# A change to a kernel

A Trainium2 kernel in Tile. Each change is traced through the code before it is run; then its result is given, and at the end why.

## The inputs

From the reference program:

~~~python
D_MODEL = 1024
BATCH = 1
SEQ = 256
DEPTH = 2
GRID_W = 64
CTX_LEN = 256
EPS = 1e-6
CONV_WIDTH = 512
CONV_K = 3
DA_HEADS = 4
DA_HEAD_DIM = 64
DA_V_DIM = 2 * DA_HEAD_DIM
DA_WIDTH = DA_HEADS * DA_V_DIM
EVEN_IN = 3 * CONV_WIDTH + 3 * DA_WIDTH
EVEN_MIX = CONV_WIDTH + DA_WIDTH
Q_BLOCK = 128
ROPE_BASE = 10000.0
LRU_WIDTH = 1024
LRU_BLOCKS = 8
LRU_BLOCK = LRU_WIDTH // LRU_BLOCKS
LRU_CONV_K = 4
LRU_C = 8.0
N_GROUPS = 4
EXPERTS_PER_GROUP = 4
N_EXPERTS = N_GROUPS * EXPERTS_PER_GROUP
D_EXPERT = 512
TOP_K = 2
N_EVEN = (DEPTH + 1) // 2
N_ODD = DEPTH // 2
kernel_name = "hybrid_conv_diffattn_rglru_hmoe_dit"
~~~

The reference program's inputs, by name, type and shape:

~~~text
x: float32 [1, 256, 1024]
c: float32 [1, 1024]
ctx: float32 [1, 256, 1024]
c_ctx: float32 [1024]
ada_w: float32 [2, 1024, 6144]
ada_b: float32 [2, 6144]
norm_mix: float32 [2, 1024]
norm_ffn: float32 [2, 1024]
ev_w_in: float32 [1, 1024, 3072]
ev_conv_w: float32 [1, 3, 512]
ev_conv_b: float32 [1, 512]
ev_q_norm: float32 [1, 64]
ev_k_norm: float32 [1, 64]
ev_lam_q1: float32 [1, 64]
ev_lam_k1: float32 [1, 64]
ev_lam_q2: float32 [1, 64]
ev_lam_k2: float32 [1, 64]
ev_sub_norm: float32 [1, 128]
ev_w_out: float32 [1, 1024, 1024]
od_w_in: float32 [1, 1024, 2048]
od_conv_w: float32 [1, 2, 4, 1024]
od_conv_b: float32 [1, 2, 1024]
od_w_a: float32 [1, 2, 8, 128, 128]
od_b_a: float32 [1, 2, 1024]
od_w_x: float32 [1, 2, 8, 128, 128]
od_b_x: float32 [1, 2, 1024]
od_lam: float32 [1, 2, 1024]
od_w_out: float32 [1, 1024, 1024]
moe_w_grp: float32 [2, 1024, 4]
moe_b_grp: float32 [2, 4]
moe_w_rt: float32 [2, 1024, 4, 4]
moe_b_rt: float32 [2, 4, 4]
moe_w_gate: float32 [2, 16, 1024, 512]
moe_w_up: float32 [2, 16, 1024, 512]
moe_w_down: float32 [2, 16, 512, 1024]
~~~

## The kernel

This version passes the check below. Parts that the changes do not touch are left out, as marked.

~~~python
import math
from collections import deque
from contextlib import ExitStack, nullcontext
import concourse.bass as bass
import concourse.tile as tile
from concourse import mybir
from concourse._compat import with_exitstack
F = mybir.dt.float32
R = mybir.dt.float32r
BF = mybir.dt.bfloat16
I32 = mybir.dt.int32
AF = mybir.ActivationFunctionType
ALU = mybir.AluOpType
AX = mybir.AxisListType.X
D = 1024
KD = 8
NT = 4
NU = 22
NP = 9
EPS = 1e-6
NE = 16
NL = 2
CAP0 = 128
CAP1 = 64
BIG = 4096
HEADS = 4
HD = 64
LAM0 = 0.8 - 0.6 * math.exp(-0.3 * 0)
@with_exitstack
def backbone(ctx: ExitStack, tc: tile.TileContext, a: dict, out: bass.AP):
    nc = tc.nc
    V, S, G, T = nc.vector, nc.scalar, nc.gpsimd, nc.tensor
    cst = ctx.enter_context(tc.tile_pool(name="cst", bufs=1))
    ps = ctx.enter_context(tc.tile_pool(name="ps", bufs=1, space=bass.MemoryType.PSUM))
    dr = ctx.enter_context(tc.tile_pool(name="dr", bufs=1, space=bass.MemoryType.DRAM))
    def view(t, shape, dt=F):
        n = math.prod(shape[1:])
        if dt != F:
            t = t.bitcast(dt)
        t = t[0:shape[0], 0:n]
        if len(shape) > 2:
            names = "abcd"[:len(shape) - 1]
            t = t.rearrange(f"p ({' '.join(names)}) -> p {' '.join(names)}", **dict(zip(names[1:], shape[2:])))
        return t
    class Ring:
        def __init__(self, pool, name, n, m):
            self.tiles = [pool.tile([128, m], F, name=f"{name}{i}") for i in range(n)]
            self.i = -1
        def next(self, shape, dt=F):
            self.i = (self.i + 1) % len(self.tiles)
            return view(self.tiles[self.i], shape, dt)
    zs_ring = Ring(ps, "bz", 4, 512)
    as_ring = Ring(ps, "ba", 4, 512)
    units = deque(range(NU))
    held = {}
    piece_turn = [0]
    def bank(shape, tag="a"):
        return (zs_ring if tag == "z" else as_ring).next(shape)
    def place(tag, n, shape, name, dt):
        m = n * 4 // mybir.dt.size(dt)
        return view(cst.tile([128, m], dt, name=name, tag=tag, bufs=1), shape)
    def piece(shape, name, dt=F):
        piece_turn[0] = (piece_turn[0] + 1) % NP
        return place(f"piece{piece_turn[0]}", 512, shape, name, dt)
    def unit(shape, name, dt=F):
        i = units.popleft()
        t = place(f"unit{i}", 2048, shape, name, dt)
        held[id(t)] = (t, i)
        return t
    def give(*vs):
        for v in vs:
            units.append(held.pop(id(v))[1])
    smalls = {}
    def small(shape, name, dt=F):
        key = (name, tuple(shape))
        if key not in smalls:
            smalls[key] = cst.tile(shape, dt, name=f"{name}_{len(smalls)}")
        return smalls[key]
    todo = deque()
    loaded = deque()
    ahead = [0]
    def load_ahead(n=None):
        if n is not None:
            ahead[0] = n
        while todo and todo[0] and len(loaded) < ahead[0] and units:
            key, shape, src = todo.popleft()
            w = unit(shape, "w")
            nc.sync.dma_start(w, src)
            loaded.append((key, w))
    def resume(n):
        assert todo.popleft() is None
        load_ahead(n)
    def wtile(key):
        if not loaded:
            load_ahead(1)
        k, w = loaded.popleft()
        assert k == key, (k, key)
        load_ahead()
        return w
    def used(*ws):
        give(*ws)
        load_ahead()
    turn = [0]
    def lo_engine():
        turn[0] += 1
        return G if turn[0] % 6 == 0 else V
    def split(hi, lo, src, eng=None, first=None):
        if first is None:
            S.activation(hi, src, AF.Copy)
        else:
            first.tensor_copy(hi, src)
        (eng or lo_engine()).tensor_sub(lo, src, hi.bitcast(F))
    def split_w(w, **engines):
        p = [unit(list(w.shape), "wsp", R) for _ in range(2)]
        c = w.shape[1] // 2
        for i in range(2):
            split(*[t[:, i * c:(i + 1) * c] for t in p], w[:, i * c:(i + 1) * c], **engines)
        used(w)
        return p
    final = [None]
    def mm3(o, l, r, start, stop):
        T.matmul(o, l[0], r[0], start=start, stop=False)
        T.matmul(o, l[0], r[1], start=False, stop=False)
        final[0] = T.matmul(o, l[1], r[0], start=False, stop=stop)
    def part(t, k):
        return [h[k // 4][:, k % 4] for h in t]
    def tokens_by(actT, key, nb):
        o = [bank([128, 512], "z") for _ in range(nb)]
        for k0 in range(0, KD, 4):
            p = split_w(wtile((*key, k0)))
            for kk in range(4):
                k = k0 + kk
                at = part(actT, k)
                for b in range(nb):
                    mm3(o[b], [t[:, b * 128:(b + 1) * 128] for t in at], [t[:, kk] for t in p], k == 0, k == KD - 1)
            give(*p)
        return o
    def split_cols(w, m, eng=None):
        p = unit([128, 2, KD, 128], "wsp", R)
        for k0 in (0, 4):
            split(p[:, 0, k0:k0 + 4], p[:, 1, k0:k0 + 4], w[:, k0:k0 + 4, m * 128:(m + 1) * 128], eng)
        return p
    def rows_by(actT, key, cols, between=lambda: None):
        w = wtile(key)
        o = None
        for m in range(2):
            p = split_cols(w, m)
            if m == 1:
                used(w)
            if m * cols % 512 == 0:
                o = bank([128, 512], "z")
            r = o[:, m * cols % 512:m * cols % 512 + cols]
            for k in range(KD):
                mm3(r, [p[:, i, k] for i in range(2)], [t[:, 0:cols] for t in part(actT, k)], k == 0, k == KD - 1)
                if k == 3:
                    between()
            give(p)
            between()
            yield r
    evict_turn = [0]
    def evict(dst, src):
        evict_turn[0] += 1
        if evict_turn[0] % 2:
            S.activation(dst, src, AF.Copy)
        else:
            V.tensor_copy(dst, src)
    pi = piece([128, 128], "pi", I32)
    G.iota(pi, pattern=[[1, 128]], base=0, channel_multiplier=-1)
    ident = cst.tile([128, 128], F, name="ident")
    V.tensor_scalar(ident, pi, 0.0, None, op0=ALU.is_equal)
    before = cst.tile([128, 128], BF, name="before")
    V.tensor_scalar(before, pi, 0.0, None, op0=ALU.is_gt)
    ones_bf = cst.tile([128, 128], BF, name="ones_bf")
    V.memset(ones_bf, 1.0)
    io16 = cst.tile([128, 16], F, name="io16")
    G.iota(io16, pattern=[[1, 16]], base=0, channel_multiplier=0, allow_small_or_imprecise_dtypes=True)
    slot0 = cst.tile([128, 128], F, name="slot0")
    G.iota(slot0, pattern=[[1, 128]], base=0, channel_multiplier=0, allow_small_or_imprecise_dtypes=True)
    slot1 = cst.tile([128, 2, 64], F, name="slot1")
    G.iota(slot1, pattern=[[BIG, 2], [1, 64]], base=0, channel_multiplier=0, allow_small_or_imprecise_dtypes=True)
    fld = cst.tile([128, 2, NT, 3], F, name="fld")
    tok = cst.tile([128, NT], F, name="tok")
    G.iota(tok, pattern=[[128, NT]], base=-BIG, channel_multiplier=1, allow_small_or_imprecise_dtypes=True)
    for i in range(2):
        V.tensor_copy(fld[:, i, :, 0], tok)
        V.tensor_scalar(fld[:, i, :, 1], tok, float(512 * i), None, op0=ALU.add)
    xt = {}
    def load_x(s):
        n = ("x", "ctx")[s]
        xt[s] = unit([128, 2, D], "x" + n)
        nc.sync.dma_start(xt[s], a[n].rearrange("o (b p) d -> p (o b) d", p=128))
    def xb(b):
        return xt[b // 2][:, b % 2]
    cT = cst.tile([128, KD, 2], F, name="cT")
    nc.sync.dma_start(cT, a["cT"])
    normT = cst.tile([128, 2, KD], F, name="normT")
    nc.sync.dma_start(normT, a["normT"])
    def w_ada(l, g):
        todo.extend((("ada", l, g, k), [128, 2048], a["ada_w"][l, k * 128:(k + 1) * 128, g * 2048:(g + 1) * 2048])
                    for k in range(KD))
    def w_half(key, src):
        todo.extend(((*key, k0), [128, 4, 512], src[:, k0:k0 + 4]) for k0 in (0, 4))
    def w_rows(key, src):
        todo.append((key, [128, KD, 256], src))
    def w_first(l, es):
        for n in ("wg", "wu"):
            for k0 in (0, 4):
                todo.extend(((n, l, e, k0), [128, 4, 512], a[n][l, e][:, k0:k0 + 4]) for e in es)
    def w_second(l, es):
        for h in range(2):
            todo.extend((("wd", l, e, h), [128, 4, 512], a["wd"][l, e, h]) for e in es)
# ... lines 212 to 239 left out
    for e in range(0, NE, 2):
        if e < NE - 2:
            w_first(1, [e + 2, e + 3])
        w_second(1, [e, e + 1])
    load_ahead(2)
    load_x(0)
    load_ahead(4)
    load_x(1)
    load_ahead(7)
    def constants():
        r = {}
        def load(n, shape, src, t=None):
            r[n] = cst.tile(shape, F, name=n) if t is None else view(t, shape)
            G.dma_start(r[n], src)
        def rows(n, m):
            return bass.AP(tensor=a[n].tensor, offset=a[n].offset, ap=[[0, 128], [1, m]])
        t = unit([128, 8, 256], "ev")
        q = t[:, 4]
        load("rope", [128, 2, 2, HD], a["rope"], t[:, 0])
        load("lamv", [128, 4, HD], rows("lamv", 4 * HD), t[:, 1])
        r["ev"] = t
        load("qkg", [128, 2, HD], rows("qkg", 2 * HD), q)
        load("subT", [128, 1], a["subT"])
        load("ecw", [128, 4, 4], a["ecw"])
        load("ocw", [128, 2, KD, 8], a["ocw"])
        load("wr", [128, 2, KD, 20], a["wr"])
        load("br", [128, 2, 20], rows("br", 40))
        return r
    sT = cst.tile([128, KD, 32], F, name="sT")
    V.memset(sT, 0.0)
    S.activation(sT[:, :, 0:2], cT, AF.Silu)
    scales, rows = {}, {}
    vectors = cst.tile([128, 512], F, name="vectors")
    V.memset(vectors, 0.0)
    def ada(l, g, tag="z"):
        m = bank([128, 512], tag)
        r = vectors
        for s in range(2):
            G.dma_start(r[s::32], a["ada_b"][l, g * 2048:(g + 1) * 2048].rearrange("(j c) -> j c", j=4))
        if g == 2:
            gains = piece([64, 512], "gains")
            V.memset(gains, 0.0)
            for s in range(2):
                G.dma_start(gains[s::32], a["norm_ffn"][l].rearrange("(j c) -> j c", j=2))
        for k in range(KD):
            w = wtile(("ada", l, g, k))
            for j in range(4):
                T.matmul(m[32 * j:32 * j + 32], sT[:, k], w[:, j * 512:(j + 1) * 512],
                         start=(k == 0), stop=(k == KD - 1), tile_position=(0, 32 * j))
            used(w)
            if k < KD - 1:
                yield
        V.tensor_add(r, m, r)
        if g == 2:
            V.scalar_tensor_tensor(r[0:64], r[0:64], 1.0, gains, op0=ALU.add, op1=ALU.mult)
        if g:
            rows[l, g] = dr.tile([2, 4, 512], F, name=f"rows{l}{g}")
            for s in range(2):
                nc.sync.dma_start(rows[l, g][s], r[s::32])
        yield
    def run(steps):
        for _ in steps:
            pass
    def mixer_scales(l):
        p = bank([128, 4, 128])
        for c in range(4):
            T.transpose(p[:, c], vectors[:, c * 128:(c + 1) * 128], ident)
        A = cst.tile([128, 2, KD], F, name=f"A{l}")
        B = cst.tile([128, 2, KD], F, name=f"B{l}")
        for s in range(2):
            for h in range(2):
                V.tensor_copy(B[:, s, 4 * h:4 * h + 4], p[:, :, 32 * h + s])
                V.scalar_tensor_tensor(A[:, s, 4 * h:4 * h + 4], p[:, :, 64 + 32 * h + s], 1.0,
                                       normT[:, l, 4 * h:4 * h + 4], op0=ALU.add, op1=ALU.mult)
        scales[l] = A, B
    def row_tile(t, l, v, s):
        src = rows[l, v // 2][s, 2 * (v % 2):2 * (v % 2) + 2]
        nc.sync.dma_start(t, bass.AP(tensor=src.tensor, offset=src.offset, ap=[[0, 128], [1, D]]))
    def gate_rows(l, v, ns):
        t = unit([128, 2, D], "gates")
        for s in range(ns):
            row_tile(t[:, s], l, v, s)
        return t
    warmed = small([128, 1], "warmed")
    def warm(f, after):
        with tc.issue_after(after.ins):
            S.activation(warmed, ident[:, 0:1], f)
    def rsqrt(dst, ss, n, shape, tag=""):
        v = small(shape, "rs_v" + tag)
        V.tensor_scalar(v, ss, 1.0 / n, EPS, op0=ALU.mult, op1=ALU.add)
        y = small(shape, "rs_y" + tag)
        S.activation(y, v, AF.Sqrt)
        V.reciprocal(y, y)
        t = small(shape, "rs_t" + tag)
        V.tensor_mul(t, y, y)
        V.tensor_mul(t, t, v)
        V.tensor_scalar(t, t, -0.5, 1.5, op0=ALU.mult, op1=ALU.add)
        V.tensor_mul(dst, y, t)
    def normed_T(l, ready=lambda s: None):
        if l == 0:
            tiles = [[unit([128, 4, 512], "hT", R) for _ in range(2)] for _ in range(2)]
            hT = [[[t[:, :, s * 256:(s + 1) * 256] for t in h] for h in tiles] for s in range(2)]
        else:
            tiles = [[unit([128, KD, 256], "hT", R) for _ in range(2)] for _ in range(2)]
            whole = unit([128, KD, 256], "hw")
            hT = [[[t[:, 0:4], t[:, 4:8]] for t in pair] for pair in tiles]
        ss = small([128, NT], "ss")
        AB = scales[l]
        for s in range(2):
            ready(s)
            for b in (2 * s, 2 * s + 1):
                S.activation(piece([128, D], "sq", BF), xb(b), AF.Square, accum_out=ss[:, b:b + 1])
            r = small([128, 2], f"rstd{s}")
            rsqrt(r, ss[:, 2 * s:2 * s + 2], float(D), [128, 2], f"x{s}")
            xn = unit([128, 2, D], "xn")
            for b in range(2):
                V.tensor_scalar(xn[:, b], xb(2 * s + b), r[:, b:b + 1], None, op0=ALU.mult)
            if l == 0 or s == 1:
                give(xt[s])
            for k in range(0, KD, 2):
                p = bank([128, 2, 256])
                for i in range(2):
                    for b in range(2):
                        T.transpose(p[:, i, b * 128:(b + 1) * 128], xn[:, b, (k + i) * 128:(k + i + 1) * 128], ident)
                h = whole[:, k:k + 2] if l and not s else piece([128, 2, 256], "hk")
                A, B = [[t[:, s, k + i:k + i + 1] for i in range(2)] for t in AB]
                V.tensor_scalar(h[:, 0], p[:, 0], A[0], B[0], op0=ALU.mult, op1=ALU.add)
                S.activation(h[:, 1], p[:, 1], AF.Identity, scale=A[1], bias=B[1])
                split(*[t[k // 4][:, k % 4:k % 4 + 2] for t in hT[s]], h)
            give(xn)
        return tiles if l == 0 else (tiles, hT, whole)
    def add_gated(b, h, y, g):
        hs = slice(h * 512, (h + 1) * 512)
        t = piece([128, 512], "gy")
        V.tensor_mul(t, y, g[:, hs])
        V.tensor_add(xb(b)[:, hs], xb(b)[:, hs], t)
    def out_proj(mixT, key, nb, gates):
        for h in range(2):
            ws = [split_w(wtile((key, h, k0))) for k0 in (0, 4)]
            for b in range(nb):
                y = bank([128, 512], "z")
                for k in range(KD):
                    mm3(y, [t[:, b * 128:(b + 1) * 128] for t in part(mixT, k)],
                        [t[:, k % 4] for t in ws[k // 4]], k == 0, k == KD - 1)
                add_gated(b, h, y, gates[:, b // 2])
            give(*ws[0], *ws[1])
    def even_mixer():
        lam = small([128, 4], "lam")
        pr = piece([128, HD], "lpr")
        for i in range(2):
            V.scalar_tensor_tensor(pr, lamv[:, 2 * i], 1.0, lamv[:, 2 * i + 1], op0=ALU.mult, op1=ALU.mult,
                                   accum_out=lam[:, i:i + 1])
        S.activation(lam[:, 0:2], lam[:, 0:2], AF.Exp)
        V.tensor_sub(lam[:, 2:3], lam[:, 0:1], lam[:, 1:2])
        V.tensor_scalar(lam[:, 3:4], lam[:, 2:3], LAM0, -1.0, op0=ALU.add, op1=ALU.mult)
        gs = small([128, 1], "gs")
        V.tensor_scalar(gs, subT, 1.0 - LAM0, None, op0=ALU.mult)
        cg, sg = [view(consts["ev"][:, 2 + i], [128, 2, 2, HD]) for i in range(2)]
        for t in range(2):
            gb = qkg[:, t:t + 1, :].to_broadcast([128, 2, HD])
            V.tensor_mul(cg[:, t], rope[:, 0], gb)
            V.tensor_mul(sg[:, t, :, 0:32], rope[:, 1, :, 0:32], qkg[:, t:t + 1, 32:64].to_broadcast([128, 2, 32]))
            V.tensor_mul(sg[:, t, :, 32:64], rope[:, 1, :, 32:64], qkg[:, t:t + 1, 0:32].to_broadcast([128, 2, 32]))
        load_ahead(5)
        hT = normed_T(0)
        def heads(t, banks):
            raw = unit([128, NT, 512], "raw")
            ss = small([128, NT, 8], "qss")
            for b, p in enumerate(banks):
                S.activation(raw[:, b], p, AF.Copy)
                sq = piece([128, 512], "qsq")
                G.tensor_mul(sq, raw[:, b], raw[:, b])
                V.tensor_reduce(ss[:, b], sq.rearrange("p (g d) -> p g d", d=HD), axis=AX, op=ALU.add)
            r = small([128, NT, 8], "qr")
            rsqrt(r, ss, float(HD), [128, NT, 8], "q")
            for b in range(NT):
                rb = r[:, b, :, None].to_broadcast([128, 8, HD])
                rw = raw[:, b].rearrange("p (g d) -> p g d", d=HD)
                t1 = piece([128, 8, HD], "r1")
                if b < 2:
                    t2 = piece([128, 8, 2, 32], "r2")
                    V.tensor_mul(t1, rw, cg[:, t, b:b + 1].to_broadcast([128, 8, HD]))
                    for i in range(2):
                        G.tensor_mul(t2[:, :, i], rw[:, :, 32 * (1 - i):32 * (2 - i)],
                                     sg[:, t, b][:, None, 32 * i:32 * i + 32].to_broadcast([128, 8, 32]))
                    V.tensor_add(t1, t1, t2.rearrange("p g i d -> p g (i d)"))
                else:
                    G.tensor_mul(t1, rw, qkg[:, t:t + 1].to_broadcast([128, 8, HD]))
                V.tensor_mul(rw, t1, rb)
            return raw
        def headsT(raw):
            tT = unit([128, HEADS, 512], "qT")
            for h in range(HEADS):
                p = bank([128, 512])
                for b in range(NT):
                    T.transpose(p[:, b * 128:(b + 1) * 128], raw[:, b, h * 128:(h + 1) * 128], ident)
                evict(tT[:, h], p)
            give(raw)
            return tT
        qraw = heads(0, tokens_by(hT, ("q",), NT))
        kraw = heads(1, tokens_by(hT, ("k",), NT))
        give(consts["ev"])
        qT = headsT(qraw)
        v = unit([128, NT, 512], "v")
        for b, p in enumerate(tokens_by(hT, ("v",), NT)):
            evict(v[:, b], p)
        kT = headsT(kraw)
        outa = unit([128, 4, 512], "outa")
        ob = unit([128, NT, 512], "ob")
        def scores(h, b):
            nk = 512 if b < 2 else 256
            k0 = 512 - nk
            e = [piece([128, 512], "e") for _ in range(2)]
            mx = small([128, 8], f"mx{(h * NT + b) % 4}")
            sp = [bank([128, 512]) for _ in range(2)]
            for m in range(2):
                T.matmul(sp[m][:, 0:nk], qT[64 * m:64 * m + 64, h, b * 128:(b + 1) * 128],
                         kT[64 * m:64 * m + 64, h, k0:512], start=True, stop=True)
            for m in range(2):
                V.tensor_reduce(mx[:, m:m + 1], sp[m][:, 0:nk], axis=AX, op=ALU.max)
# ... lines 460 to 467 left out
        def values(st):
            h, b, nk, e, mx, (p, o) = st
            k0 = 512 - nk
            for c in range(nk // 128):
                T.transpose(p[:, c * 128:(c + 1) * 128], e[:, c * 128:(c + 1) * 128], ident)
            wT = piece([128, 512], "wT")
            S.activation(wT[:, 0:nk], p[:, 0:nk], AF.Copy)
            for c in range(nk // 128):
                T.matmul(o[:, 0:128], wT[:, c * 128:(c + 1) * 128], v[:, k0 // 128 + c, h * 128:(h + 1) * 128],
                         start=(c == 0), stop=(c == nk // 128 - 1))
            V.tensor_scalar(ob[:, b, h * 128:(h + 1) * 128], o[:, 0:128], mx[:, 6:7], None, op0=ALU.mult)
        def attention():
            st = None
            for h in range(HEADS):
                for b in range(NT):
                    nx = scores(h, b)
                    if st is not None:
                        values(st)
                    st = nx
                    yield
            values(st)
            yield
        att = attention()
        it = (o for i in range(6) for o in rows_by(hT, ("conv", i), 512, lambda: next(att, None)))
        for m in range(4):
            o = next(it)
            cx = piece([128, 512], "cx")
            S.activation(cx, o, AF.Copy)
            o = next(it)
            t = piece([128, 2, 256], "ct")
            V.tensor_mul(t, o.rearrange("p (s n) -> p s n", s=2), cx.rearrange("p (s n) -> p s n", s=2))
            y = piece([128, 2, 256], "cy")
            V.tensor_scalar(y, t, ecw[:, m, 1:2], ecw[:, m, 3:4], op0=ALU.mult, op1=ALU.add)
            V.scalar_tensor_tensor(y[:, :, 1:256], t[:, :, 0:255], ecw[:, m, 0:1], y[:, :, 1:256],
                                   op0=ALU.mult, op1=ALU.add)
            V.scalar_tensor_tensor(y[:, :, 0:255], t[:, :, 1:256], ecw[:, m, 2:3], y[:, :, 0:255],
                                   op0=ALU.mult, op1=ALU.add)
            V.tensor_mul(outa[:, m], next(it), y.rearrange("p s n -> p (s n)"))
            if m in (1, 2):
                run(ada(0, m))
        next(it, None)
        run(ada(1, 0))
        mixer_scales(1)
        run(att)
        give(*hT[0], *hT[1], qT, kT, v)
        mixT = [[unit([128, 4, 512], "mixT", R) for _ in range(2)] for _ in range(2)]
        for m in range(4):
            split(*part(mixT, m), outa[:, m])
        ss = small([128, NT, 4], "oss")
        for b in range(NT):
            sq = piece([128, 512], "osq")
            G.tensor_mul(sq, ob[:, b], ob[:, b])
            V.tensor_reduce(ss[:, b], sq.rearrange("p (g d) -> p g d", d=128), axis=AX, op=ALU.add)
        r = small([128, NT, 4], "orr")
        rsqrt(r, ss, 128.0, [128, NT, 4], "o")
        for b in range(NT):
            o = ob[:, b].rearrange("p (g d) -> p g d", d=128)
            V.tensor_mul(o, o, r[:, b, :, None].to_broadcast([128, 4, 128]))
        for h in range(HEADS):
            p = bank([128, 512])
            for b in range(NT):
                T.transpose(p[:, b * 128:(b + 1) * 128], ob[:, b, h * 128:(h + 1) * 128], ident)
            hi, lo = part(mixT, 4 + h)
            S.activation(hi, p, AF.Copy, scale=gs)
            V.scalar_tensor_tensor(lo, p, gs, hi.bitcast(F), op0=ALU.mult, op1=ALU.subtract)
        give(outa, ob)
        return mixT
    def moe_rows(l, ns):
        AB = []
        for s in range(ns):
            t = unit([128, 2, D], "AB")
            row_tile(t[:, 0], l, 4, s)
            row_tile(t[:, 1], l, 3, s)
            AB.append(t)
        return AB
    def moe_norm(l, nb, AB, fill=lambda: None):
        h2, ts = [], []
        lg = small([128, nb, 20], "lg")
        ss = small([128, NT], "ss2")
        def norm(b):
            if b % 2 == 0:
                ts.append(unit([128, 2, D], "h2"))
            j = piece([128, D], "sq", BF)
            S.activation(j, xb(b), AF.Square, accum_out=ss[:, b:b + 1])
            r = small([128, 1], f"rstd{b}")
            rsqrt(r, ss[:, b:b + 1], float(D), [128, 1], f"m{b}")
            h = ts[b // 2][:, b % 2]
            V.scalar_tensor_tensor(h, xb(b), r, AB[b // 2][:, 0], op0=ALU.mult, op1=ALU.mult)
            V.tensor_add(h, h, AB[b // 2][:, 1])
            h2.append(h)
        def logits(b):
            lp = bank([128, 20])
            for c0 in (0, 4):
                p = bank([128, 4, 128])
                for c in range(4):
                    T.transpose(p[:, c], h2[b][:, (c0 + c) * 128:(c0 + c + 1) * 128], ident)
                hT = piece([128, 4, 128], "h2T")
                evict(hT, p)
                for c in range(4):
                    T.matmul(lp, hT[:, c], wr[:, l, c0 + c], start=(c0 + c == 0), stop=(c0 + c == KD - 1))
            V.tensor_add(lg[:, b], lp, br[:, l])
        for b in range(nb):
            norm(b)
            if b:
                logits(b - 1)
            fill()
        logits(nb - 1)
        give(*AB)
        return h2, ts, lg
    def first_max(e, nb, oh, f, tag):
        m = small([128, nb], "fm_m" + tag)
        V.tensor_reduce(m, e, axis=AX, op=ALU.max)
        V.tensor_tensor(oh, e, m[:, :, None].to_broadcast([128, nb, 4]), op=ALU.is_lt)
        io4 = io16[:, None, 0:4].to_broadcast([128, nb, 4])
        V.scalar_tensor_tensor(oh, oh, 64.0, io4, op0=ALU.mult, op1=ALU.add)
        V.tensor_reduce(f, oh, axis=AX, op=ALU.min)
        V.tensor_tensor(oh, io4, f[:, :, None].to_broadcast([128, nb, 4]), op=ALU.is_equal)
        return m
    def route(nb, lg, cap):
# ... lines 587 to 593 left out
        V.tensor_reduce(psel, gx, axis=AX, op=ALU.add)
# ... lines 595 to 599 left out
        V.tensor_reduce(es, et, axis=AX, op=ALU.add)
# ... lines 601 to 612 left out
        V.tensor_add(Mb, oh[:, 0], oh[:, 1])
        pp = bank([128, nb + 1, 16])
        for b in range(nb + 1):
            for c in range(min(b + 1, nb)):
                T.matmul(pp[:, b], before if c == b else ones_bf, Mb[:, c], start=(c == 0), stop=(c == min(b, nb - 1)))
        pos = small([128, 2, nb], "pos")
        tmp = piece([128, 2, nb, 16], "rtmp")
        V.tensor_mul(tmp, oh, pp[:, None, 0:nb].to_broadcast([128, 2, nb, 16]))
        V.tensor_reduce(pos, tmp, axis=AX, op=ALU.add)
        w = small([128, 2, nb], "wsel")
        d = small([128, nb], "wd")
# ... lines 624 to 626 left out
        V.tensor_scalar(dn, d, 1.0, None, op0=ALU.add)
# ... lines 628 to 631 left out
        V.scalar_tensor_tensor(key, gf[:, None].to_broadcast([128, 2, nb]), 4.0, ef, op0=ALU.mult, op1=ALU.add)
        V.scalar_tensor_tensor(key, key, float(BIG), pos, op0=ALU.mult, op1=ALU.add)
        mc = small([128, 1], "mc")
        V.tensor_reduce(mc, pp[:, nb], axis=AX, op=ALU.max)
        over = small([128, 4], "over")
        V.tensor_scalar(over, slot0[:, 0:4], 128.0, float(cap), op0=ALU.mult, op1=ALU.add)
        V.tensor_scalar(over, over, mc, None, op0=ALU.is_lt)
        nr = small([128, 1], "nr")
        V.tensor_reduce(nr, over, axis=AX, op=ALU.add)
        nri = small([128, 1], "nri", I32)
        V.tensor_copy(nri, nr)
        return oh, pos, key, w, nri
    def put_parts(dst, p):
        if isinstance(dst, tuple):
            S.activation(dst[0], p, AF.Copy)
            V.tensor_sub(dst[1], p, dst[0].bitcast(F))
        else:
            evict(dst, p)
    def sliced(dst, c):
        return tuple(d[:, c] for d in dst) if isinstance(dst, tuple) else dst[:, c]
    def transposed(dst, src, nk):
        n = min(nk, 4)
        for c0 in range(0, nk, n):
            p = bank([128, n, 128])
            for c in range(n):
                T.transpose(p[:, c], src[:, (c0 + c) * 128:(c0 + c + 1) * 128], ident)
            put_parts(sliced(dst, slice(c0, c0 + n)), p)
        return dst
    def slots_by(actT, srcs, nk, done=used):
        o = bank([128, 512])
        n = 128 // len(srcs)
        for k0 in range(0, nk, 4):
            ws = [get(k0) for get in srcs]
            for k in range(4):
                for i, w in enumerate(ws):
                    T.matmul(o[i * n:(i + 1) * n], actT[:, k0 + k, i * n:(i + 1) * n], w[:, k],
                             start=(k0 + k == 0), stop=(k0 + k == nk - 1))
            done(*ws)
        return o
    silu = [None]
    def act_of(gp, up, gate=None):
        s = piece([128, 512], "silu")
        silu[0] = S.activation(s, gp, AF.Silu)
        t = piece([128, 512], "act")
        if gate is None:
            V.tensor_mul(t, up, s)
        else:
            V.scalar_tensor_tensor(t, up, gate, s, op0=ALU.mult, op1=ALU.mult)
        return t
    def down(t, y, srcs, done=used):
        actT = transposed(piece([128, 4, 128], "actT"), t, 4)
        for h in range(2):
            evict(y[:, h * 512:(h + 1) * 512], slots_by(actT, [s[h] for s in srcs], 4, done))
    def wget(n, l, e):
        return lambda k0: wtile((n, l, e, k0))
    def dget(l, e):
        return [lambda k0, h=h: wtile(("wd", l, e, h)) for h in range(2)]
    def slots_of(key, w, nb, target, off):
        Sl = piece([128, nb, 128], "Sl")
        Sw = piece([128, nb, 128], "Sw")
        ts = piece([128, 4, 128], "St")
        for b in range(nb):
            t = ts[:, b]
            V.tensor_scalar(Sl[:, b], target, key[:, 0, b:b + 1], off, op0=ALU.subtract, op1=ALU.is_equal)
            V.tensor_scalar(t, target, key[:, 1, b:b + 1], off, op0=ALU.subtract, op1=ALU.is_equal)
            V.tensor_scalar(Sw[:, b], Sl[:, b], w[:, 0, b:b + 1], None, op0=ALU.mult)
            V.scalar_tensor_tensor(Sw[:, b], t, w[:, 1, b:b + 1], Sw[:, b], op0=ALU.mult, op1=ALU.add)
            V.tensor_add(Sl[:, b], Sl[:, b], t)
        return Sl, Sw
    def gather_slots(hgT, h2, Sl):
        for c0 in range(0, KD, 4):
            p = bank([128, 4, 128])
            for c in range(4):
                k = c0 + c
                for b, h in enumerate(h2):
                    T.matmul(p[:, c], h[:, k * 128:(k + 1) * 128], Sl[:, b], start=(b == 0), stop=(b == len(h2) - 1))
            put_parts(sliced(hgT, slice(c0, c0 + 4)), p)
    def spill_rounds(l, cap, h2, key, w, nri, hy, buf, z=None):
        n = nc.values_load(nri[0:1, 0:1], min_val=0, max_val=4, skip_runtime_bounds_check_because="a sum of four compares")
        nb = len(h2)
        def keep(*ws):
            pass
        with tc.If(n > 0):
            more = unit([128, 2, D], "buf")
            buf = [view(t.rearrange("p a b -> p (a b)"), [128, 4, 512]) for t in (buf, more)]
            gates = gate_rows(l, 5, nb // 2)
            wide = unit([128, 2, D], "SwT") if nb == NT else gates
            SwT = view(wide[:, 1], [128, nb, 128])
            hgT, y = hy[:, 0].rearrange("p (k n) -> p k n", k=KD), hy[:, 1]
            turn = [0]
            if z is not None:
                V.memset(y, 0.0)
                for b in range(2 * NT):
                    G.dma_start(z[b * 128:(b + 1) * 128], y)
            cur = small([128, 128], "cur")
            V.tensor_scalar(cur, slot0, float(cap), None, op0=ALU.add)
            with tc.For_i(0, n, 1):
                with tc.For_i(0, NE, 1) as e:
                    def dyn(src):
                        def get(k0):
                            turn[0] += 1
                            t = buf[turn[0] % 2]
                            nc.sync.dma_start(t, src.rearrange("o p k f -> (o p) k f")[:, k0:k0 + 4])
                            return t
                        return get
                    Sl, Sw = slots_of(key, w, nb, cur, 0.0)
                    transposed(SwT, Sw.rearrange("p b n -> p (b n)"), nb)
                    gather_slots(hgT, h2, Sl)
                    t = act_of(*[slots_by(hgT, [dyn(a[m][l, bass.ds(e, 1)])], KD, keep) for m in ("wg", "wu")])
                    down(t, y, [[dyn(a["wd"][l, bass.ds(e, 1), h]) for h in range(2)]], keep)
                    for b in range(nb):
                        for h in range(2):
                            o = bank([128, 512])
                            T.matmul(o, SwT[:, b], y[:, h * 512:(h + 1) * 512], start=True, stop=True)
                            add_gated(b, h, o, gates[:, b // 2])
                    V.tensor_scalar(cur, cur, float(BIG), None, op0=ALU.add)
                V.tensor_scalar(cur, cur, 128.0 - NE * BIG, None, op0=ALU.add)
            give(more, gates, *([wide] if nb == NT else []))
    def moe0(AB):
        steps = ada(1, 1)
        h2, ts, lg = moe_norm(0, NT, AB, lambda: [next(steps, None) for _ in range(2)])
        load_ahead(12)
        h2d = dr.tile([NT * 128, D], F, name="h2d")
        for b in range(NT):
            nc.sync.dma_start(h2d[b * 128:(b + 1) * 128], h2[b])
        hg = unit([128, 2, D], "hg")
        G.memset(hg, 0.0)
        oh, pos, key, w, nri = route(NT, lg, CAP0)
        V.tensor_copy(fld[:, :, :, 2], w)
        of = piece([128, 2 * NT, NE, 3], "of")
        V.tensor_mul(of, oh.rearrange("p i b e -> p (i b) e")[:, :, :, None].to_broadcast([128, 2 * NT, NE, 3]),
                     fld.rearrange("p i b f -> p (i b) f")[:, :, None, :].to_broadcast([128, 2 * NT, NE, 3]))
        tp = bank([128, NE, 3])
        for i in range(2):
            at = piece([128, NT, 128], "at")
            for b in range(NT):
                V.tensor_scalar(at[:, b], slot0, pos[:, i, b:b + 1], None, op0=ALU.is_equal)
                T.matmul(tp.rearrange("p e f -> p (e f)"), at[:, b], of[:, i * NT + b].rearrange("p e f -> p (e f)"),
                         start=(i + b == 0), stop=(i == 1 and b == NT - 1))
        tid = small([128, NE, 2], "tid", I32)
        V.tensor_scalar(tid, tp[:, :, 0:2], float(BIG), None, op0=ALU.add)
        last = small([128, NL, NT], "last")
        for j in range(NL):
            V.tensor_scalar(last[:, j], slot0[:, 0:NT], -128.0, float(BIG), op0=ALU.mult, op1=ALU.add)
            V.tensor_scalar(last[:, j], last[:, j], tp[:, NE - NL + j, 0:1], None, op0=ALU.add)
        tg = small([128, NE], "tg")
        V.tensor_copy(tg, tp[:, :, 2])
        z = dr.tile([2 * NT * 128, D], F, name="z")
# ... lines 780 to 782 left out
        def put(e, i):
            st = G.indirect_dma_start(
                out=z, out_offset=bass.IndirectOffsetOnAxis(ap=tid[:, e, 1:2], axis=0),
                in_=ys[:, i], in_offset=None, bounds_check=2 * NT * 128 - 1, oob_is_err=False)
            for q in puts:
                tc.declare_no_dep(st.ins, q.ins, reason="rows of other tokens")
            puts.append(st)
        def fetch(e):
            G.indirect_dma_start(out=hg[:, e % 2], out_offset=None, in_=h2d,
                                 in_offset=bass.IndirectOffsetOnAxis(ap=tid[:, e, 0:1], axis=0),
                                 bounds_check=NT * 128 - 1, oob_is_err=False)
        own = piece([128, NT, 128], "own")
        ot = piece([128, NT, 128], "ot")
# ... lines 796 to 799 left out
        def first(e):
            hgT = unit([128, 2, KD, 128], "hgT", R)
            parts = (hgT[:, 0], hgT[:, 1])
            if e == 0:
                gather_slots(parts, h2, own)
                give(*ts)
            else:
                transposed(parts, hg[:, e % 2], KD)
            hT = [[hgT[:, i, 0:4], hgT[:, i, 4:8]] for i in range(2)]
            o = [tokens_by(hT, (n, 0, e), 1)[0] for n in ("wg", "wu")]
            give(hgT)
            return act_of(*o, tg[:, e:e + 1])
        def second(e, t):
            at = (piece([128, 4, 128], "actT", R), piece([128, 4, 128], "actT", R))
            transposed(at, t, 4)
            for h in range(2):
                p = split_w(wtile(("wd", 0, e, h)))
                o = bank([128, 512])
                for k in range(4):
                    mm3(o, [a[:, k] for a in at], [a[:, k] for a in p], k == 0, k == 3)
                give(*p)
                hs = slice(h * 512, (h + 1) * 512)
                if e < NE - NL:
                    evict(ys[:, e % 2, hs], o)
                else:
                    y = yl[e - NE + NL]
                    put_parts((y[:, 0, hs], y[:, 1, hs]), o)
        V.memset(ys[:, 1], 0.0)
        for j in range(NL):
            put(NE - NL + j, 1)
        for e in range(1, 3):
            fetch(e)
        t = first(0)
        load_ahead(9)
        yl = []
        for e in range(NE):
            t2 = first(e + 1) if e + 1 < NE else None
            if e < NE - 3:
                fetch(e + 3)
            second(e, t)
            t = t2
            if e < NE - NL:
                put(e, e % 2)
            if e == NE - NL - 1:
                yl = [unit([128, 2, D], "yl", R) for _ in range(NL)]
        warm(AF.Sqrt, silu[0])
        give(hg, ys)
        gates = gate_rows(0, 5, 2)
        own = unit([128, NL, NT, 128], "own", R)
# ... lines 849 to 861 left out
        def ready(s):
            for b in (2 * s, 2 * s + 1):
                for h in range(2):
                    p = bank([128, 512], "az"[s])
                    for n in range(2 * NL):
                        T.matmul(p, own[:, n // 2, b], yl[n // 2][:, n % 2, h * 512:(h + 1) * 512],
                                 start=(n == 0), stop=(n == 2 * NL - 1))
                    add_gated(b, h, p, gates[:, s])
            if s == 1:
                give(gates, own, *yl)
        return ready
    def moe1(AB):
        nb = 2
        load_ahead(13)
        h2, ts, lg = moe_norm(1, nb, AB)
        oh, pos, key, w, nri = route(nb, lg, CAP1)
# ... lines 878 to 880 left out
        hgTs = hgTs.rearrange("p i (k n) -> p i k n", k=KD)
        SwTs = view(ys[:, 1], [128, 2, nb, 128])
        acc = [[bank([128, 512], "z") for _ in range(2)] for _ in range(nb)]
        def first(pr):
            e = 2 * pr
            Sl, Sw = slots_of(key, w, nb, slot1.rearrange("p a b -> p (a b)"), -float(e * BIG))
            hgT = hgTs[:, pr % 2]
            gather_slots(hgT, h2, Sl)
            SwT = transposed(SwTs[:, pr % 2], Sw.rearrange("p b n -> p (b n)"), nb)
            return SwT, act_of(*[slots_by(hgT, [wget(n, 1, e + i) for i in range(2)], KD) for n in ("wg", "wu")])
        def second(pr, st):
            e = 2 * pr
            SwT, t = st
            y = ys[:, 0]
            down(t, y, [dget(1, e + i) for i in range(2)])
            for b in range(nb):
                for h in range(2):
                    T.matmul(acc[b][h], SwT[:, b], y[:, h * 512:(h + 1) * 512], start=(pr == 0), stop=(pr == 7))
        st = first(0)
        for pr in range(NE // 2):
            st2 = first(pr + 1) if pr < 7 else None
            second(pr, st)
            st = st2
# ... lines 904 to 907 left out
    def decay_rates():
        cl = cst.tile([128, 2, KD, 4], F, name="cl")
# ... lines 910 to 912 left out
        V.tensor_scalar(t1, lam, 0.0, 2.0, op0=ALU.min, op1=ALU.mult)
        V.tensor_sub(t1, t1, lam)
        S.activation(t1, t1, AF.Exp)
        V.tensor_scalar(t2, t1, 2.0, None, op0=ALU.add)
# ... lines 917 to 926 left out
        V.scalar_tensor_tensor(t0, t3, 2.0, t0, op0=ALU.mult, op1=ALU.add)
        V.tensor_scalar(t1, t0, -8.0, None, op0=ALU.mult)
        V.tensor_scalar(t2, t0, 8.0, None, op0=ALU.mult)
        return cl
    def odd_mixer(ready):
# ... lines 932 to 934 left out
        give(w)
        load_ahead(5)
        tiles, hT, whole = normed_T(1, ready)
        load_ahead(2)
        wax = []
        items = [(way, d) for way in range(2) for d in range(2)]
        us, st, H = {}, {}, {}
        last = []
        def table(*args, **kw):
            with tc.issue_after(last.pop().ins) if last else nullcontext():
                last.append(S.activation(*args, **kw))
        def z(i):
# ... lines 947 to 949 left out
            if i == 0:
                ps = wz
            else:
                w = wtile(("u", i))
                ps = [split_cols(w, m) for m in range(2)]
                used(w)
            o = [bank([128, 2, 256], "z") for _ in range(2)]
            for m, s in ((0, 0), (1, 0), (0, 1), (1, 1)) if i == 0 else ((0, 0), (0, 1), (1, 0), (1, 1)):
                for k in range(KD):
                    mm3(o[m][:, s], [ps[m][:, n, k] for n in range(2)], part(hT[s], k), k == 0, k == KD - 1)
# ... lines 960 to 963 left out
        def conv(i):
            uc = unit([128, 4, 512], "uc")
            for n, (way, d) in enumerate(items):
# ... lines 967 to 971 left out
                for j in range(4):
                    tap = ocw[:, way, f, (j if way else 3 - j):(j if way else 3 - j) + 1]
                    if j == 0:
                        G.tensor_scalar(c, src, tap, ocw[:, way, f, 4:5], op0=ALU.mult, op1=ALU.add)
                    else:
                        V.scalar_tensor_tensor(c[:, :, j:256], src[:, :, 0:256 - j], tap, c[:, :, j:256],
                                               op0=ALU.mult, op1=ALU.add)
# ... lines 979 to 981 left out
        def gate(i):
            uc = st[i][0]
            rr = unit([128, 4, 512], "rr")
            st[i].append(rr)
            for n, (way, d) in enumerate(items):
                f = 2 * i + d
                ii = piece([128, 512], "ii")
                for g, (dst, bi) in enumerate(((rr[:, n], 5), (ii, 6))):
                    p = bank([128, 512])
                    T.matmul(p, wax[g][:, way, f], uc[:, n], start=True, stop=True)
                    table(dst, p, AF.Sigmoid, bias=ocw[:, way, f, bi:bi + 1])
                G.tensor_mul(uc[:, n], uc[:, n], ii)
        def factors(pair):
            for i in pair:
                st[i].append(unit([128, 4, 512], "b"))
# ... lines 997 to 1023 left out
        def yrows(i):
            w = wtile(("y", i))
            o = bank([128, 2, 256], "z")
            for m in range(2):
                for k in range(KD):
                    T.matmul(o[:, m], w[:, k, m * 128:(m + 1) * 128], whole[:, k], start=(k == 0), stop=(k == KD - 1))
                ys.append(o[:, m])
            used(w)
        def gelu(fs):
            for f in fs:
                table(gy[:, f], ys[f], AF.Gelu_apprx_tanh)
# ... lines 1035 to 1060 left out
        def mix(fs):
            gelu(fs)
            for d in fs:
                V.tensor_mul(gy[:, d], gy[:, d], H[d])
                split(*part(mixT, d), gy[:, d])
        def outs(k0, order):
            ws = [split_w(wtile(("od_out", h, k0)), first=None if k0 else V) for h in range(2)]
            for h, b in order:
                for k in range(k0, k0 + 4):
                    mm3(y[b][h], [t[:, b * 128:(b + 1) * 128] for t in part(mixT, k)],
                        [t[:, k % 4] for t in ws[h]], k == 0, k == KD - 1)
            give(*ws[0], *ws[1])
# ... lines 1073 to 1080 left out
        AB = moe_rows(1, 1)
# ... lines 1082 to 1089 left out
    steps = ada(0, 0)
    run(steps)
    mixer_scales(0)
    consts = constants()
# ... lines 1094 to 1100 left out
    AB = moe_rows(0, 2)
# ... lines 1102 to 1106 left out
_OUTS = [((1, 256, 1024), "float32")]
def _layout(i):
    import numpy as np
    def kp(w):
        *lead, n, f = w.shape
        w = w.reshape(*lead, n // 128, 128, f)
        return np.swapaxes(w, -3, -2)
    def halves(w):
        w = kp(w)
        return np.moveaxis(w.reshape(*w.shape[:-1], 2, 512), -2, -4)
    def vec(v):
        v = v.reshape(*v.shape[:-1], v.shape[-1] // 128, 128)
        return np.moveaxis(v, -1, 0)
# ... lines 1120 to 1154 left out
def kernel(**inputs):
# ... lines 1156 to 1162 left out
    for name, v in _layout({k: _np.asarray(v) for k, v in inputs.items()}).items():
        v = _np.ascontiguousarray(v)
        arrays[f"in_{name}_dram"] = v
        args[name] = nc.dram_tensor(f"in_{name}_dram", v.shape, _mybir.dt.from_np(v.dtype), kind="ExternalInput").ap()
    shape, dtype = _OUTS[0]
    out = nc.dram_tensor("out_0_dram", shape, _mybir.dt.from_np(_np.dtype(dtype)), kind="ExternalOutput").ap()
# ... lines 1169 to 1173 left out
~~~

## The check

Each version is built for the chip and then run in the instruction-level simulator with its race detector on. The run must end, and the outputs must be finite and agree with the reference within bounds. A version can fail by a data race, a semaphore race, a deadlock, NaN or inf, wrong values, a read of memory that it has not written, or a refusal by the build. The simulator fills memory that was never written with NaN and refuses most reads of bytes that still belong to an earlier tile. Tile gives a tile its slot at its first write; tiles of one tag take their slots in the order in which the code first writes them, while other ready work may be reordered; a deadlock over slots is found when the kernel is built.

## Change 1, to the kernel above

~~~diff
--- before.py
+++ after.py
@@ -16,7 +16,7 @@
 KD = 8
 NT = 4
 NU = 22
-NP = 9
+NP = 7
 EPS = 1e-6
 NE = 16
 NL = 2
~~~

### Trace

1. The diff has one hunk: `NP = 9` becomes `NP = 7`. `NP` is read in `piece`, in `piece_turn[0] = (piece_turn[0] + 1) % NP`, so the tags `piece0`..`piece8` shrink to `piece0`..`piece6`. Each tag is one [128, 512] float slot with `bufs=1`. Units, PSUM rings, semaphores and shapes are unchanged. SBUF use falls by 2 x 2 KiB per partition, so space is no question.

2. What the constant governs: `place` makes a fresh tile under the tag on every call. A piece numbered i now shares its only slot with piece i+7, where before it was i+9. The first write of i+7 takes the slot only after every accessor of i has finished. The question at each site is therefore whether an access of piece i depends on, or is itself, the first write of piece i+7.

3. Short-lived sites first. In `normed_T`, `sq` is junk output and `hk` is read by its own `split` at once. In `heads`, `qsq`, `r1` and `r2` are consumed within their own iteration, at distances of 1 or 2. In `add_gated`, `gy` is read by the very next add. These stay well below 7.

4. `moe1`: `act_of` makes `act` in `first(pr)`. Then come `actT` of `second(pr-1)`, the pieces `Sl`, `Sw`, `St`, `silu`, `act` of `first(pr+1)`, and `actT` of `second(pr)`. That puts `act(pr)` and `actT(pr)` at distance 7 in a middle trip, on the same slot. Does the write need the old tile still held? `transposed` reads `src` by `T.transpose(p[:, c], ...)` into a bank, and only then `put_parts(...)` writes `actT` from `p`. All reads of `act` are in that single group of four, before the first write, so the release precedes it. No cycle here from the printed lines.

5. `moe0`: `act(e)`, two `actT` of `second(e-1)`, `silu` and `act` of `first(e+1)`, then two `actT` of `second(e)`: distances 5 and 6. These do not reach the slot of `act(e)`.

6. Attention alone: `scores` makes two pieces by `e = [piece([128, 512], "e") for _ in range(2)]`, and `values` makes one, `wT`. One step after the first makes three: e0(n), e1(n), wT(n-1). From e0(n) to wT(n) the distance is 5, so attention by itself fits. Some of `scores` is left out; the count uses its printed pieces.

7. Attention interleaved with the convolution: `rows_by` calls `between()` at `k == 3` and again after `give(p)`, so each `next(it)` runs two attention steps. Neither `split_cols` nor `wtile` takes a piece.
   First trip, m = 0: the first `next(it)` runs steps 1 and 2, making 2 + 3 pieces. Then `cx = piece([128, 512], "cx")` takes number i and `S.activation(cx, o, AF.Copy)` writes it.
   The second `next(it)` runs steps 3 and 4: e0, e1, wT, e0, e1, wT, numbers i+1 to i+6. Then `t = piece([128, 2, 256], "ct")` is number i+7.

8. Does i+7 fall on the slot of i? (i+7) % 7 = i % 7, so `cx` and `ct` have one tag and one slot. The first write of `ct` is `V.tensor_mul(t, o.rearrange(...), cx.rearrange(...))`, and this instruction also reads `cx`. Its output slot is freed only once `cx` is released, and `cx` is released only after its last accessor, which is this same multiply. The instruction waits on itself. With 9 tags, i+7 fell on a different slot and the multiply had its own output.

9. Could reordering open it? The two ends of the cycle are one instruction, so no order of other work separates them. Could the left-out lines of `scores` shift the distance? One more piece per call would make it 9, which would have closed the same cycle in the passing version with 9 tags; the printed count of 2 is the consistent reading.

10. The remaining piece of that loop, `cy`: it is i+8, and the third `next(it)` adds six pieces before `V.tensor_mul(outa[:, m], next(it), y...)`, a distance of 6 that would have held. Trips m = 1 and m = 2 repeat the `cx`/`ct` distance of 7 while attention lasts. It has 17 steps, six per m, so the first trip already meets the fault.

11. Weighing: the only fault traced is the self-wait of `ct` on `cx`. It is independent of schedule and lies in the slot allocation, so it comes before any value is computed. The forecast is that slot allocation finds no way forward when the kernel is built, and reports a deadlock.

Verdict before the run: it deadlocks (chance of passing: 3 in 100).

### Result

The version deadlocked.

~~~text
DeadlockException: Deadlock detected!
Tile w_1794 (needed by I-1795, InstDMACopy from kernel.py::88) is waiting for a slot of tag 'unit20' of pool 'cst' (bufs=1); all of that tag's slots are held by hT_216.
Tile w_1302 (needed by I-1303, InstDMACopy from kernel.py::88) is waiting for a slot of tag 'unit6' of pool 'cst' (bufs=1); all of that tag's slots are held by w_662.
Tile w_1454 (needed by I-1455, InstDMACopy from kernel.py::88) is waiting for a slot of tag 'unit12' of pool 'cst' (bufs=1); all of that tag's slots are held by w_950.
Tile w_1499 (needed by I-1500, InstDMACopy from kernel.py::88) is waiting for a slot of tag 'unit16' of pool 'cst' (bufs=1); all of that tag's slots are held by w_1250.
Tile w_1802 (needed by I-1803, InstDMACopy from kernel.py::88) is waiting for a slot of tag 'unit1' of pool 'cst' (bufs=1); all of that tag's slots are held by qT_778.
Tile w_1523 (needed by I-1524, InstDMACopy from kernel.py::88) is waiting for a slot of tag 'unit9' of pool 'cst' (bufs=1); all of that tag's slots are held by w_1268.
Tile w_1292 (needed by I-1293, InstDMACopy from kernel.py::88) is waiting for a slot of tag 'unit14' of pool 'cst' (bufs=1); all of that tag's slots are held by wsp_1176.
Tile wsp_1304 (needed by I-1305, InstActivation from kernel.py::109) is waiting for a slot of tag 'unit2' of pool 'cst' (bufs=1); all of that tag's slots are held by w_718.
Tile wsp_1377 (needed by I-1378, InstActivation from kernel.py::109) is waiting for a slot of tag 'unit8' of pool 'cst' (bufs=1); all of that tag's slots are held by w_801.
Tile w_1918 (needed by I-1919, InstDMACopy from kernel.py::88) is waiting for a slot of tag 'unit17' of pool 'cst' (bufs=1); all of that tag's slots are held by ob_800.
Tile ct_944 (needed by I-945, InstTensorTensor from kernel.py::498) is waiting for a slot of tag 'piece5' of pool 'cst' (bufs=1); all of that tag's slots are held by cx_869.
[cut]
~~~

## Trying a fix

Steps 7 and 8 found this fault: `ct_944`, wanted at kernel.py::498 for tag `piece5`, waits on `cx_869`, which that same multiply reads. The message is cut after this line. Keeping `cx` in the still unused `outa[:, m]` takes it out of the piece rotation.

~~~diff
--- before.py
+++ after.py
@@ -492,5 +492,5 @@
         for m in range(4):
             o = next(it)
-            cx = piece([128, 512], "cx")
+            cx = outa[:, m]
             S.activation(cx, o, AF.Copy)
             o = next(it)
~~~

The multiply then holds no piece as input, and `outa[:, m]` is overwritten only after `ct` has read it. No memory is added. `cy` still sees six pieces before its last read. With `ct` and `cy` between steps, `wT` can come 7 after `e[0]`, but its write follows the transposes into PSUM, so that pair can release. Left-out pieces in `route` and `odd_mixer` remain the risk; the count favours passing. Chance of passing: 83 in 100.

The patched version passed the check.

The run confirms that the multiply no longer waits on its own input; it tested this one line with `NP = 7`, and not on a chip. The patch cures the fault, keeps the change whole and gives up no overlap that the lines show. "`cy` still sees six pieces before its last read" holds for two trips: the third adds one, the fourth none. The forecast left open the left-out pieces; the check now covers them.

## Why change 1 failed

The rule is stated with the check: a tile takes its slot at its first write. With `bufs=1` in `place`, that write must wait until every use of the tag's earlier tile is over, so an instruction cannot both read the old tile and first write the new one. In the passing kernel nine tags put the two tiles on different slots.

On a chip. The build stops while the instructions are being ordered, so no program exists and nothing reaches a chip.

The trace in hindsight. The forecast was right, and steps 7 and 8 decided it. In step 10, "The remaining piece of that loop, `cy`" leaves out `gains`, which `run(ada(0, m))` takes at m = 2, after that trip's multiply, so nothing changes. "Six per m" holds for the first two trips; the third has the last five of the 17 steps. Step 6 counts attention by itself; with `ct` and `cy` between two steps the distance from `e[0]` to its `wT` grows to 7. The patched version still has that distance and passed. Steps 6, 7 and 9 rested on the partly left-out `scores`; the message, with both tiles on one tag, fits two pieces per call. Steps 4 and 5 recount to 7 and to 5 and 6, and the patched version passed with these distances.

To carry over. When a change shrinks a rotation of one-slot tags, count the allocations between each tile and its last reader, including those made by generators advanced in between, and check whether any use of the old tile is itself, or has to wait for, the first write of the tile that reuses the tag.
